# A change to a kernel

A Trainium2 kernel in raw Bass. Each change is traced through the code before it is run; then its result is given, and at the end why.

## The inputs

From the reference program:

~~~python
D_MODEL = 1024
BATCH = 1
SEQ = 512
DEPTH = 1
ATTN_HEADS = 8
ATTN_HEAD_DIM = 64
ATTN_V_DIM = 2 * ATTN_HEAD_DIM
ATTN_QBLOCK = 128
LAMBDA_BASE = 0.8
LAMBDA_SCALE = 0.6
LAMBDA_DECAY = 0.3
NUM_BUCKETS = 32
MAX_DISTANCE = 128
SSM_EXPAND = 2
D_INNER = SSM_EXPAND * D_MODEL
SSM_HEAD_DIM = 64
SSM_HEADS = D_INNER // SSM_HEAD_DIM
SSM_GROUPS = 8
SSM_HEADS_PER_GROUP = SSM_HEADS // SSM_GROUPS
D_STATE = 128
CONV_WIDTH = 4
SSM_CHUNK = 128
CONV_DIM = D_INNER + 2 * SSM_GROUPS * D_STATE
N_BRANCHES = 2
N_EXPERTS = 32
TOP_K = 4
D_EXPERT = D_MODEL
SWIGLU_LIMIT = 7.0
SWIGLU_ALPHA = 1.702
MOE_BLOCK = 128
RMS_EPS = 1e-6
SSM_EPS = 1e-5
Q_COLS = ATTN_HEADS * 2 * ATTN_HEAD_DIM
K_COLS = ATTN_HEADS * 2 * ATTN_HEAD_DIM
V_COLS = ATTN_HEADS * ATTN_V_DIM
Z_COLS = D_INNER
XBC_COLS = CONV_DIM
DT_COLS = SSM_HEADS
GATE_COLS = N_BRANCHES * D_MODEL
IN_COLS = Q_COLS + K_COLS + V_COLS + Z_COLS + XBC_COLS + DT_COLS + GATE_COLS
~~~

The reference program's inputs, by name, type and shape:

~~~text
x: float32 [1, 512, 1024]
g_mix: float32 [1, 1024]
w_in: float32 [1, 1024, 11296]
q_norm_g: float32 [1, 64]
k_norm_g: float32 [1, 64]
lambda_q1: float32 [1, 64]
lambda_k1: float32 [1, 64]
lambda_q2: float32 [1, 64]
lambda_k2: float32 [1, 64]
attn_sub_g: float32 [1, 128]
rel_bias: float32 [32, 8]
w_attn_o: float32 [1, 1024, 1024]
conv_w: float32 [1, 4, 4096]
conv_b: float32 [1, 4096]
dt_bias: float32 [1, 32]
a_log: float32 [1, 32]
d_skip: float32 [1, 32]
ssm_norm_g: float32 [1, 2048]
w_ssm_o: float32 [1, 2048, 1024]
w_out: float32 [1, 1024, 1024]
g_ffn: float32 [1, 1024]
w_router: float32 [1, 1024, 32]
b_router: float32 [1, 32]
w1: float32 [1, 32, 1024, 2048]
b1: float32 [1, 32, 2048]
w2: float32 [1, 32, 1024, 1024]
b2: float32 [1, 32, 1024]
~~~

## The kernel

This version passes the check below. Parts that the changes do not touch are left out, as marked.

~~~python
import math
from contextlib import ExitStack
import numpy as np
import concourse.bass as bass
from concourse import mybir
F32 = mybir.dt.float32
F32R = mybir.dt.float32r
I32 = mybir.dt.int32
U32 = mybir.dt.uint32
ALU = mybir.AluOpType
ACT = mybir.ActivationFunctionType
AX = mybir.AxisListType.X
P = 128
D = 1024
T = 512
KT = D // P
NT = T // P
HEADS = 8
# ... lines 19 to 24 left out
PIECES = 9
MRAW, MSPLIT = 3, 3
TILE_PIECES = 5
GRAW, GSPLIT = 2, 2
# ... lines 29 to 77 left out
RMS_EPS = 1e-6
SSM_EPS = 1e-5
# ... lines 80 to 85 left out
SMALL = {}
# ... lines 87 to 91 left out
N_SMALL = _o
# ... lines 93 to 98 left out
N_CONST = _o
class Signal:
    def __init__(self, sem, per_step=1, unit=1, base=0):
        self.sem, self.per_step, self.unit = sem, per_step, unit
        self.first = base + (1 if unit == 1 else 0)
    def at(self, step, k):
        assert k > 0 or self.first or not isinstance(step, int) or step > 0
        return step * (self.per_step * self.unit) + (k * self.unit + self.first)
# ... lines 107 to 109 left out
class Again:
    def __init__(self, sem, base):
        self.sem, self.base = sem, base
    def at(self, n):
        return self.base + n
class Chain:
    def __init__(self, sem, per_step=0):
        self.sem, self.per_step, self.base, self.n = sem, per_step, 0, 0
# ... lines 118 to 123 left out
        at = self.base + self.n
# ... lines 125 to 132 left out
        self.t, self.size, self.at = tensor, size, 0
    def reset(self, at=0):
        self.at = at
# ... lines 136 to 152 left out
def decoder_layer(nc, x, small, consts, onehot_rows, gffn, rel_bias, par, w_mix, w_dt, w_tail, w_rt, w1, w2, b12,
                  tok_ids, pads, out):
    with ExitStack() as ctx:
# ... lines 156 to 171 left out
        proj_b = bank[0:2]
        s_b = bank[2:4]
        m0_b, m1_b, spare_b, y_b = bank[4:8]
        big = sb("big", [P, 24576])
        big_base = nc.sbuf_base - 4 * 24576
        keep = sb("keep", [P, 23552])
        keep_base = nc.sbuf_base - 4 * 23552
        smalls = sb("smalls", [P, N_SMALL])
        cst = sb("cst", [P, N_CONST])
        eps = sb("eps", [P, 4])
        lam_t = sb("lam_t", [P, HD + 4])
        def sm(name):
            o, w = SMALL[name]
            return smalls[:, o:o + w]
        def cn(name, a=0, n=None):
            o, w = CONST[name]
            return cst[:, o + a:o + (w if n is None else a + n)]
        ident, tri, after, ones, block_ones = cn("ident"), cn("tri"), cn("after"), cn("ones"), cn("block")
        loop_mem, keep_mem = Arena(big, 24576), Arena(keep, 23552)
# ... lines 191 to 193 left out
        attnT = keep_mem.take(HEADS, T)
        ssmT = keep_mem.take(2 * HEADS, T)
        split_mem = Arena(keep, 20480)
        split_mem.reset(12288)
        hT = keep[:, 0:KT * T].rearrange("p (a n) -> p a n", a=KT)
        loop_mem.take(2 * KT, T)
        mraw = loop_mem.take(MRAW, D)
        loop_mark = loop_mem.at
        conv = loop_mem.take(4, T)
        xb = loop_mem.take(NT, 3 * P)
        qk = loop_mem.take(2, T)
        vz = loop_mem.take(NT, VZ)
        aux = sb("aux", [P, 2048])
        aux_base = nc.sbuf_base - 4 * 2048
# ... lines 208 to 216 stand in the diff
        state = ext_mem.take(GW)
        xdt = ext_mem.take(GW)
        xw = ext_mem.take(GW)
        xd = ext_mem.take(GW)
        st = sb("st", [P, 32])
        yn = sb("yn", [P, GW])
        yn_of = (yn[:], sq[:, 1, 0:GW], sq[:, 1, GW:2 * GW], yn[:])
        at_diff = (slice(0, P), slice(P, 3 * P), slice(0, 3 * P), slice(0, T))
        biasT = sb("biasT", [P, GW])
        dT = loop_mem.take(NT, T)
# ... lines 227 to 232 left out
        h_hi, h_lo = parts("h_hi", [P, KT, T], big_base, 0), parts("h_lo", [P, KT, T], big_base, KT * T)
# ... lines 234 to 238 left out
        seg_of = (aux[:, 3 * T:4 * T].rearrange("p (k n) -> p k n", k=2), dT[:, 2:4, 0:2 * P])
        wm_hi = [parts(f"wm_hi{n}", [P, KT, P], base, at) for n, (base, at) in enumerate(spots)]
        wm_lo = [parts(f"wm_lo{n}", [P, KT, P], base, at + D) for n, (base, at) in enumerate(spots)]
        xin = keep[:, 12288:16384]
# ... lines 243 to 247 left out
        consts_in, x_in, wdt_in = sem("consts_in"), [sem(f"x_in{t}") for t in range(NT)], sem("wdt_in")
        ident_in, small_in, dist_in = sem("ident_in"), sem("small_in"), sem("dist_in")
        rms_ready, eps_ready = sem("rms_ready"), sem("eps_ready")
        h_ready, hT_banks, hT_read = sem("h_ready"), sem("hT_banks"), sem("hT_read")
        hhi_ready, hlo_ready = sem("hhi_ready"), sem("hlo_ready")
        pick_in, dtp_ready, dtp_read = sem("pick_in"), sem("dtp_ready"), sem("dtp_read")
# ... lines 254 to 256 left out
        acum_ready, acum_out = Again(dt_read, 2), rows_in[0]
        dist_ready, dist_read, dist_out, lam_ready = sem("dist_ready"), sem("dist_read"), sem("dist_out"), sem("lam_ready")
        piece_in = [sig(f"piece_in{n}", PIECES // MRAW, 16) for n in range(MRAW)]
        phi_ready, plo_ready = sig("phi_ready", PIECES), sig("plo_ready", PIECES)
        bias_in = sig("bias_in", 1, 16)
        proj_done = sig("proj_done", 10)
# ... lines 263 to 284 left out
        ghi_ready, glo_ready, gpiece_used = (sig("ghi_ready", GSTEP), sig("glo_ready", GSTEP),
                                             sig("gpiece_used", GSTEP))
        mixhi_ready, mixlo_ready = sem("mixhi_ready"), sem("mixlo_ready")
        sigm_ready, attn_out_read, ssm_out_read = sig("sigm_ready", 4), sig("attn_out_read", 2), sig("ssm_out_read", 2)
        merged_ready, mhi_ready, mlo_ready = sig("merged_ready", 2), sig("mhi_ready", 2), sig("mlo_ready", 2)
        gffn_in, wrt_in, b12_in = Again(ident_in, 16), Again(wdt_in, 16), Again(small_in, 16)
        res_ready, wout_used, x1_ready = sem("res_ready"), sem("wout_used"), sem("x1_ready")
        x1T_ready, x1T_read, rstd_ready = Again(hT_banks, 2 * NT), Again(hT_read, 2 * NT), Again(rms_ready, NT)
        gw_ready, x1g_ready, h2_ready = Again(hlo_ready, NT), Again(hhi_ready, 2 * NT), Again(h_ready, NT)
        h2_out = [sem(f"h2_out{t}") for t in range(2)]
        logit_ready, mask_ready, pos_ready = sem("logit_ready"), sem("mask_ready"), sem("pos_ready")
        hot_ready, hot_used, table_ready, slots_ready = (sem("hot_ready"), sem("hot_used"), Again(dtp_ready, 1),
                                                         Again(dtp_read, 1))
        iota_ready, route_consts = Chain(sem("iota_ready")), sem("route_consts")
        total_ready, count_ready, order_ready, rank_ready, blocks_ready = (
            Again(dist_ready, 1), Again(cums_ready, 1), Again(dist_read, 1), Again(dt_ready, 1), Again(a_ready, 1))
        wgt_ready, wexp_ready, many_ready, halves_ready = (sem("wgt_ready"), sem("wexp_ready"), sem("many_ready"),
                                                           sem("halves_ready"))
# ... lines 303 to 309 stand in the diff
        ta_ready, ah_ready, al_ready = sig("ta_ready", 2), sig("ah_ready", 2), sig("al_ready", 2)
        sl_ready, u_ready, act_ready, yrow_ready = (sig("sl_ready", 2), sig("u_ready", 2), sig("act_ready", 2),
                                                    sig("yrow_ready", 2))
# ... lines 313 to 316 left out
        gate_first = Again(sums_ready.sem, sums_ready.at(HEADS - 1, 2))
        rows_first, hotf_ready = Again(lam_ready, 2), Again(decays_ready, 3)
# ... lines 319 to 321 left out
        fin_in = [Again(x_in[t], 32) for t in range(NT)]
# ... lines 323 to 326 left out
        mix_hi, mix_lo = parts("mix_hi", [P, 3 * KT, T], big_base, 8192), parts("mix_lo", [P, 3 * KT, T], keep_base, 0)
        mixT = keep[:, 0:12288].rearrange("p (a n) -> p a n", a=3 * KT)
        mergedT = keep[:, 12288:16384].rearrange("p (a n) -> p a n", a=KT)
        merged_lo = parts("merged_lo", [P, KT, T], keep_base, 12288)
        merged_hi = parts("merged_hi", [P, KT, T], big_base, 20480)
        graw = keep[:, 20480:20480 + GRAW * D].rearrange("p (s n) -> p s n", s=GRAW)
        wout_in = (Again(piece_in[0].sem, (HEADS * PIECES // MRAW + 2) * 16),
                   Again(piece_in[1].sem, (HEADS * PIECES // MRAW + 1) * 16),
                   Again(piece_in[2].sem, (HEADS * PIECES // MRAW + 1) * 16))
        wout_third, third_in = keep[:, 22528:22528 + D], Again(dist_out, 32)
# ... lines 337 to 341 left out
        first_raw = keep[:, 12288:12288 + D]
# ... lines 343 to 365 left out
        iota_i, mask, before, total = rt.take(NID).bitcast(I32), rt.take(NT, E), rt.take(NT, E), rt.take(E)
# ... lines 367 to 400 left out
        small_mem = Arena(keep, 20480)
        small_mem.reset(17920 + 2 * P)
        x_s, a_s = small_mem.take(4, P), small_mem.take(4, P)
        b12_raw = keep[:, 20480:20480 + D + 512]
        tok_f, hot_b, hot_s = keep[:, 5632:5632 + T], keep[0:CAP, 6144:6144 + T], keep[:, 9728:9728 + T]
        tok_i = keep[:, 10240:10240 + T].bitcast(I32)
        diag_b, diag_s = (keep[:, at:at + T].rearrange("p (t c) -> p t c", t=NT) for at in (10240, 6144))
        diag_m = keep[:, 12288:12288 + TOPK * P].rearrange("p (k c) -> p k c", k=TOPK)
# ... lines 409 to 418 left out
        with nc.Block() as block:
# ... lines 420 to 428 left out
            def _(sp):
                for n in range(GRAW):
                    sp.sem_inc(graw_in[n].sem, 2 * 16)
# ... lines 432 to 440 stand in the diff
                sp.dma_start(conv.rearrange("p a b -> p (a b)")[0:32, 0:HEADS], rel_bias).then_inc(dist_in, 16)
# ... lines 442 to 447 stand in the diff
                sp.dma_start(par_sb[:], par).then_inc(consts_in, 16)
                o, w = CONST["pick"]
                for n in range(2):
                    sp.dma_start(pick_rows[2 * E * n:2 * E * (n + 1)], consts[0:2 * E, o:o + w]).then_inc(pick_in, 16)
                sp.dma_start(mraw[:, 2], w_mix[0, 2]).then_inc(piece_in[2].sem, 16)
                def load(p):
                    sp.wait_ge(plo_ready.sem, plo_ready.at(0, p - MRAW + 1))
                    sp.dma_start(mraw[:, p % MRAW], w_mix[0, piece_of(p)]).then_inc(piece_in[p % MRAW].sem, 16)
                sp.wait_ge(dist_read, 1)
                sp.dma_start(dist_rows, conv[0:HEADS, 1, 0:GL]).then_inc(dist_out, 16)
                load(3)
                sp.wait_ge(dist_out, 16)
                sp.dma_start(bias_rows, toeplitz(dist_rows)).then_inc(dist_out, 16)
                for p in range(4, 7):
                    load(p)
                sp.wait_ge(dist_out, 32)
# ... lines 464 to 472 left out
                with sp.Fori(0, HEADS - 1) as i:
                    for p in range(PIECES):
                        sp.wait_ge(plo_ready.sem, plo_ready.at(i + 1, p - MRAW + 1))
# ... lines 476 to 485 left out
                for p, m in enumerate(GATES):
                    sp.wait_ge(plo_ready.sem, plo_ready.at(HEADS, p - MRAW + 1))
# ... lines 488 to 493 left out
                sp.wait_ge(proj_done.sem, proj_done.at(HEADS - 1, 10))
# ... lines 495 to 498 left out
            def _(pool):
                prime(pool, seg_ready, xs_ready, gidx_ready, sidx_ready, pickb_ready, picks_ready, *spare_used[0:2])
                pool.wait_ge(decays_ready, 3)
                with pool.Fori(0, HEADS) as i:
# ... lines 503 to 514 left out
                    def make_xs(u):
# ... lines 516 to 524 left out
                        pool.tensor_tensor(xd.rearrange("p (h c) -> p h c", h=HPG), xv,
                                           bcast_inner(smalls[:, bass.ds(h4 + dsk, HPG)], HD),
# ... lines 527 to 533 left out
            def _(act):
                prime(act, sigz_ready, phi_ready, ghi_ready, sigm_ready, mhi_ready, taps_ready, silu_ready, proj_read, root_ready, m0_read, decay_ready, exp_ready, yn_ready,
# ... lines 536 to 538 left out
                ch = act_step
                ch.start(act)
                act.preload_act_table_set("natural_log_exp_and_others")
# ... lines 542 to 549 stand in the diff
                    for half in range(2):
                        act.wait_ge(hT_read, 2 * t + half + 1)
                        r = (slice(None), slice(4 * half, 4 * half + 4), slice(t * P, (t + 1) * P))
                        act.activation(h_hi[r], hT[r], ACT.Copy).then_inc(hhi_ready, 1)
                def split(j, p):
                    act.wait_ge(piece_in[p % MRAW].sem, piece_in[p % MRAW].at(j, p // MRAW + 1))
                    apart(act, eps_ready)
                    if p >= 6:
                        act.wait_ge(proj_done.sem, proj_done.at(j, 0))
                        act.activation(vz_hi[:, (p - 6) * D:(p - 5) * D], mraw[:, p % MRAW], ACT.Copy).then_inc(
                            phi_ready.sem, 1)
                        return
                    if p >= 3:
                        act.wait_ge(proj_done.sem, proj_done.at(j, p - 2))
                    elif not isinstance(j, int) or j > 0:
                        act.wait_ge(proj_done.sem, proj_done.at(j - 1, p + 4))
                    act.activation(wm_hi[p % MSPLIT][:].rearrange("p a b -> p (a b)"), mraw[:, p % MRAW],
                                   ACT.Copy).then_inc(phi_ready.sem, 1)
                def tap(j, n):
                    act.wait_ge(proj_done.sem, proj_done.at(j, n + 1))
                    if n == 3:
                        act.wait_ge(ydiag_ready.sem, ydiag_ready.at(j, 0))
                    elif not isinstance(j, int):
                        act.wait_ge(m0_ready.sem, m0_ready.at(j - 1, 4))
                        if n == 2:
                            act.wait_ge(m1_ready.sem, m1_ready.at(j - 1, 7))
                    apart(act, eps_ready)
                    p0 = j * NPAR
                    act.activation(conv[:, n], proj_b[n % 2][:], ACT.Identity,
# ... lines 579 to 591 stand in the diff
                act.wait_ge(lam_ready, 1)
                ch.link(act.activation(lam_t[:, HD:HD + 2], lam_t[:, HD:HD + 2], ACT.Exp))
# ... lines 594 to 607 stand in the diff
                act.activation(a_all[:], cum[:, 0], ACT.Copy).then_inc(acum_ready.sem, 1)
                act.activation(eacum[:], cum[:, 0], ACT.Exp).then_inc(decays_ready, 1)
                act.activation(wend[:], cum[:, 1], ACT.Exp)
                act.activation(eaend[:], cum[:, 2], ACT.Exp).then_inc(decays_ready, 1)
                act.wait_ge(acum_ready.sem, acum_ready.at(2))
# ... lines 613 to 619 stand in the diff
                def body(i, more):
                    ch.start(act, i)
                    def silu(n):
                        act.wait_ge(conv_ready.sem, conv_ready.at(i, n + 1))
                        act.activation(conv[:, n], conv[:, n], ACT.Silu).then_inc(silu_ready.sem, 1)
                    def squares(n):
                        act.wait_ge(proj_done.sem, proj_done.at(i, 5 + n))
                        act.wait_ge(scores_ready.sem, scores_ready.at(i, 0))
                        act.wait_ge(m1_read.sem, m1_read.at(i, 0))
                        ch.link(act.activation(qk[:, n], proj_b[n][:], ACT.Copy))
                        act.activation(sq[:, n], proj_b[n][:], ACT.Square).then_inc(proj_read.sem, 1)
                    def root(n):
                        act.wait_ge(sums_ready.sem, sums_ready.at(i, n + 1))
                        ch.link(act.activation(sq[:, n], s_b[n][:], ACT.Ln, bias=eps[:, 0:1], scale=1.0 / HD))
                        act.activation(sq[:, n], sq[:, n], ACT.Exp, scale=-0.5).then_inc(root_ready.sem, 1)
                    def take_vz(t):
                        act.wait_ge(proj_done.sem, proj_done.at(i, 7 + t))
# ... lines 637 to 641 left out
                        ch.link(act.activation(vz[:, t], proj_b[t % 2][:, 0:VZ], ACT.Copy))
                        act.activation(ez, proj_b[t % 2][:, P:VZ], ACT.Exp, scale=-1.0).then_inc(proj_read.sem, 1)
# ... lines 644 to 646 left out
                    def take_xb(u):
                        act.wait_ge(m0_ready.sem, m0_ready.at(i, u + 1))
                        act.wait_ge(xs_ready.sem, xs_ready.at(i, 0))
                        act.activation(xb[:, u], m0_b[:, 0:3 * P], ACT.Copy).then_inc(m0_read.sem, 1)
# ... lines 651 to 669 left out
                    def norm_y(u, k):
# ... lines 671 to 675 left out
                        act.activation(yn_of[u], ybuf, ACT.Copy, scale=st[:, 16:17]).then_inc(yn_ready.sem, 1)
# ... lines 677 to 722 left out
                    if more:
                        tap(i + 1, 0)
# ... lines 725 to 728 left out
                    if more:
                        tap(i + 1, 1)
                        take_y(0, 7)
                        split(i + 1, 4)
                    else:
                        take_y(0, 7)
                        act.wait_ge(graw_in[0].sem, graw_in[0].at(0, landed_raw(0, 2)))
                        act.wait_ge(proj_done.sem, proj_done.at(i, 10))
                        act.activation(g_hi[0][:].rearrange("p a b -> p (a b)"), first_raw, ACT.Copy).then_inc(
                            ghi_ready.sem, 1)
                        act.wait_ge(plo_ready.sem, plo_ready.at(HEADS, len(GATES)))
# ... lines 740 to 742 left out
                    if more:
                        tap(i + 1, 2)
                    act.wait_ge(m1_ready.sem, m1_ready.at(i, 8))
                    act.activation(sq[:, 0], m1_b[:], ACT.Square).then_inc(osq_ready.sem, 1)
# ... lines 747 to 751 left out
                    ch.link(act.activation(sq[:, 1], s_b[0][:], ACT.Ln, bias=eps[:, 0:1], scale=1.0 / P))
                    act.activation(sq[:, 1], sq[:, 1], ACT.Exp, scale=-0.5).then_inc(oroot_ready.sem, 1)
                    take_y(2, 9)
                    if more:
                        assert ch.n == ch.per_step, ("links per step", ch.n)
# ... lines 757 to 770 stand in the diff
                    dve.tensor_scalar(xt, xt, st[:, t:t + 1], None, ALU.mult).then_inc(h_ready, 1)
                def take_hT(t):
                    for half in range(2):
                        b = 2 * t + half
                        dve.wait_ge(hT_banks, b + 1)
                        if b == 0:
                            dve.wait_ge(small_in, 16)
                        dve.tensor_tensor(hT[:, 4 * half:4 * half + 4, t * P:(t + 1) * P],
                                          hT_bank(b)[:].rearrange("p (a b) -> p a b", a=4),
                                          bcast_inner(smalls[:, 4 * half:4 * half + 4], P), ALU.mult).then_inc(hT_read, 1)
                def low(t):
                    r = (slice(None), slice(None), slice(t * P, (t + 1) * P))
                    dve.wait_ge(hhi_ready, 2 * (t + 1))
                    dve.tensor_tensor(h_lo[r], hT[r], h_hi[r].bitcast(F32), ALU.subtract).then_inc(hlo_ready, 1)
                def split(j, p):
                    dve.wait_ge(phi_ready.sem, phi_ready.at(j, p + 1))
                    if p >= 6:
                        c = slice((p - 6) * D, (p - 5) * D)
                        hi, lo = vz_hi[:, c], vz_lo[:, c]
                    else:
                        hi, lo = (w[p % MSPLIT][:].rearrange("p a b -> p (a b)") for w in (wm_hi, wm_lo))
                    dve.tensor_tensor(lo, mraw[:, p % MRAW], hi.bitcast(F32), ALU.subtract).then_inc(plo_ready.sem, 1)
                def taps(j, n):
                    dve.wait_ge(taps_ready.sem, taps_ready.at(j, n + 1))
                    for s in (1, 2, 3):
                        w = par_sb[:, bass.ds(j * NPAR + (4 * n + 3 - s), 1)]
                        ins = dve.scalar_tensor_tensor(out=conv[:, n, s:T], in0=proj_b[n % 2][:, 0:T - s],
                                                       scalar=w, in1=conv[:, n, s:T], op0=ALU.mult, op1=ALU.add)
# ... lines 799 to 820 stand in the diff
                ch.link(dve.tensor_tensor_reduce(lam_t[:, 0:HD], sm("lq1"), sm("lk1"), 1.0, 0.0, ALU.mult, ALU.add,
# ... lines 822 to 828 stand in the diff
                dve.wait_ge(lam_ready, 2)
                ch.link(dve.tensor_tensor(eps[:, 2:3], lam_t[:, HD + 1:HD + 2], lam_t[:, HD:HD + 1], ALU.subtract))
# ... lines 831 to 836 stand in the diff
                ch.link(dve.tensor_scalar(a_all[:], dtv[:], -1.0, None, ALU.mult))
                ch.link(dve.tensor_scalar(eaend[:], dtv[:], 0.0, None, ALU.max))
                dve.tensor_tensor(wend[:], dtv[:], a_all[:], ALU.max).then_inc(dt_read, 1)
                dve.wait_ge(dt_read, 2)
# ... lines 841 to 852 stand in the diff
                def body(i, more):
                    ch.start(dve, i)
# ... lines 855 to 861 left out
                    def masked_cb(u):
                        dve.wait_ge(m1_ready.sem, m1_ready.at(i, 2 * u + 1))
                        dve.wait_ge(mix_ready.sem, mix_ready.at(i, u))
                        dve.tensor_tensor(cbm, m1_b[:, 0:P], tri, ALU.mult).then_inc(m1_read.sem, 1)
                    def logits(u):
# ... lines 867 to 872 left out
                        for m in range(2):
                            if n > near:
                                dve.tensor_scalar(L[:, m, 0:n - near], s_b[m][:, 0:n - near],
                                                  far[:, bass.ds(i, 1)], None, ALU.add)
                            ins = dve.tensor_tensor(L[:, m, n - near:n], s_b[m][:, n - near:n],
# ... lines 878 to 880 left out
                        ch.link(dve.tensor_reduce(st[:, 8:10], L[:, :, 0:n], AX, ALU.max))
                        dve.tensor_scalar(st[:, 8:10], st[:, 8:10], -1.0, None, ALU.mult).then_inc(max_ready.sem, 1)
# ... lines 883 to 887 left out
                    def make_diff(u, k):
                        n, to = (u + 1) * P, diff[:, at_diff[u]]
# ... lines 890 to 894 left out
                        dve.scalar_tensor_tensor(out=to, in0=L[:, 1, 0:n], scalar=st[:, 13:14],
                                                 in1=to, op0=ALU.mult, op1=ALU.add).then_inc(
# ... lines 897 to 961 left out
                    if more:
                        taps(i + 1, 0)
# ... lines 964 to 968 left out
                    if more:
                        taps(i + 1, 1)
                        split(i + 1, 4)
                        taps(i + 1, 2)
                    else:
# ... lines 974 to 977 left out
                        for n, p in enumerate(MIX_ORDER[0:MIX_EARLY]):
                            rows_ = (slice(None), slice(2 * p, 2 * p + 2))
# ... lines 980 to 983 left out
                    dve.scalar_tensor_tensor(out=attnT[:, bass.ds(i, 1), :].rearrange("p a b -> p (a b)"),
                                             in0=m1_b[:], scalar=sm("subg"), in1=sq[:, 1], op0=ALU.mult,
# ... lines 986 to 988 left out
                    if more:
                        assert ch.n == ch.per_step, ("links per step", ch.n)
# ... lines 991 to 1002 stand in the diff
                    for k in range(4):
                        c = t * D + (4 * half + k) * P
                        ins = pe.transpose(hT_bank(b)[:, k * P:(k + 1) * P], xin[:, c:c + P], ident)
                    ins.then_inc(hT_banks, 1)
                pe.wait_ge(dist_in, 32)
                rb = conv.rearrange("p a b -> p (a b)")[0:32, 0:HEADS]
# ... lines 1009 to 1017 stand in the diff
                            k = r * NT + j
                            ins = pe.matmul(m0_b[j * SSM_H:(j + 1) * SSM_H, :], wdt[:, k], hT[:, k],
                                            start=(r == 0), stop=(r == KT // NT - 1))
                    ins.then_inc(dtp_ready, 1)
                def sum_dt():
                    pe.wait_ge(pick_in, 32)
                    pe.wait_ge(dtp_read, 1)
                    for t in range(NT):
                        ins = pe.matmul(m1_b[:, t * SSM_H:(t + 1) * SSM_H], diff[:, t * P:(t + 1) * P], pick_rows[:],
# ... lines 1027 to 1041 left out
                def project(j, n, k0=0, k1=KT):
                    if k0 == 0:
                        free_proj(j, n)
                        pe.wait_ge(plo_ready.sem, plo_ready.at(j, n + 1))
                    hi, lo = wm_hi[n % MSPLIT], wm_lo[n % MSPLIT]
                    to = (*proj_b, spare_b, y_b)[n] if isinstance(j, int) and j == HEADS else proj_b[n % 2]
                    for k in range(k0, k1):
                        for w, h in ((hi, h_hi), (hi, h_lo), (lo, h_hi)):
                            ins = pe.matmul(to[:], w[:, k], h[:, k], start=(k == 0 and w is hi and h is h_hi),
# ... lines 1051 to 1072 stand in the diff
                        free_proj(i, 6 + t)
                        pe.wait_ge(plo_ready.sem, plo_ready.at(i, PIECES))
                        hi, lo = (w[:].rearrange("p (a b) -> p a b", a=KT) for w in (vz_hi, vz_lo))
                        for k in range(KT):
                            for h, w in ((h_hi, hi), (h_hi, lo), (h_lo, hi)):
                                ins = pe.matmul(proj_b[t % 2][:, 0:VZ], h[:, k, t * P:(t + 1) * P], w[:, k],
                                                start=(k == 0 and h is h_hi and w is hi),
                                                stop=(k == KT - 1 and h is h_lo))
                        ins.then_inc(proj_done.sem, 1)
                    def turn_xb(u):
# ... lines 1083 to 1085 left out
                        for n in range(3):
                            ins = pe.transpose(m0_b[:, n * P:(n + 1) * P], conv[:, n, u * P:(u + 1) * P], ident)
                        ins.then_inc(m0_ready.sem, 1)
                    def sum_squares(n):
# ... lines 1090 to 1093 left out
                        pe.matmul(s_b[n][:], block_ones, sq[:, n], start=True, stop=True).then_inc(sums_ready.sem, 1)
                    def scores(u):
# ... lines 1096 to 1100 left out
                        for m in range(2):
                            r = slice(m * HD, (m + 1) * HD)
                            ins = pe.matmul(s_b[m][:, 0:n], qk[r, 0, u * P:(u + 1) * P], qk[r, 1, 0:n], start=True,
                                            stop=True)
                        ins.then_inc(scores_ready.sem, 1)
                    def cb(u):
# ... lines 1107 to 1110 left out
                        pe.matmul(m1_b[:, 0:P], conv[:, 2, c], conv[:, 3, c], start=True, stop=True).then_inc(
                            m1_ready.sem, 1)
                    def y_and_state(u):
# ... lines 1114 to 1124 left out
                        if u < NT - 1:
                            pe.wait_ge(m1_read.sem, m1_read.at(i, 2 * u + 1))
                            pe.matmul(m1_b[:, P:P + GW], xb[:, u, 2 * P:3 * P], xw, start=True, stop=True).then_inc(
# ... lines 1128 to 1187 left out
                    pe.matmul(s_b[0][:], ones, sq[:, 0], start=True, stop=True).then_inc(osum_ready.sem, 1)
# ... lines 1189 to 1233 left out
            def _(sp):
# ... lines 1235 to 1252 left out
                for t in range(NT):
                    if t:
                        sp.wait_ge(glo_ready.sem, glo_ready.at(0, N + 7 - t))
                    sp.dma_start(x1_buf[:, t], x_rows[t * P:(t + 1) * P, :]).then_inc(x_in[t], 16)
                sp.wait_ge(gpiece_used.sem, gpiece_used.at(0, N))
                sp.wait_ge(mlo_ready.sem, mlo_ready.at(0, KT))
                sp.dma_start(wrt_sb.rearrange("p a b -> p (a b)"), w_rt).then_inc(wrt_in.sem, 16)
                sp.dma_start(gcol, gffn[0:1, :].rearrange("a (k p) -> p (a k)", p=P),
                             allow_slow_non_contiguous=True).then_inc(wrt_in.sem, 16)
                sp.dma_start(gffn_sb, gffn).then_inc(gffn_in.sem, 16)
                for n in range(SPLIT):
                    sp.dma_start(first[n], w1[0, n]).then_inc(first_in[n].sem, 16)
                sp.wait_ge(y_filled, 16 * HEADS)
                sp.wait_ge(glo_ready.sem, glo_ready.at(0, N + KT))
                for n in range(2):
                    r = slice(2 * E * n, 2 * E * n + E)
                    sp.dma_start(b12_raw[r, :].rearrange("e (a n) -> e a n", a=3), b12.rearrange(
                        "e (a h n) -> e a h n", a=3, h=2)[:, :, n, :]).then_inc(b12_in.sem, 16)
# ... lines 1271 to 1371 left out
            def _(pe):
                def piece(i, m, to, x, start, stop):
                    pe.wait_ge(glo_ready.sem, glo_ready.at(i, piece_count(i, m)))
                    hi, lo = g_hi[m % GSPLIT], g_lo[m % GSPLIT]
# ... lines 1376 to 1450 left out
                def positions(t):
                    pe.wait_ge(mask_ready, t + 1)
                    to = bank[6][:, (NT + t) * E:(NT + t + 1) * E]
                    if t:
                        pe.matmul(to, ones, mask[:, 0] if t == 1 else before[:, t], start=True, stop=False)
                    pe.matmul(to, tri, mask[:, t], start=(t == 0), stop=True).then_inc(pos_ready, 1)
# ... lines 1457 to 1561 left out
                def gate_up_b(u, s, n, first=False):
# ... lines 1563 to 1565 left out
                    hi, lo = x_hi[:, n], x_lo[:, n]
# ... lines 1567 to 1582 left out
                def down_b(u, s, n):
                    pe.wait_ge(lo_ready, u + 1)
                    for k in (2 * n, 2 * n + 1):
                        hi, lo = a_hi[:, k], a_lo[:, k]
# ... lines 1587 to 1722 left out
            def _(act):
                def split(i, m):
                    act.wait_ge(proj_done.sem, proj_done.at(HEADS, len(GATES)))
                    act.wait_ge(graw_in[m % GRAW].sem, graw_in[m % GRAW].at(i, landed_raw(i, m)))
                    act.activation(g_hi[m % GSPLIT][:].rearrange("p a b -> p (a b)"), graw[:, m % GRAW],
                                   ACT.Copy).then_inc(ghi_ready.sem, 1)
# ... lines 1729 to 1752 left out
                def body(i):
                    for j in range(2):
                        m = j * TILE_PIECES
                        for g in range(2):
                            act.wait_ge(attn_out_read.sem if g == 0 else ssm_out_read.sem,
                                        (attn_out_read if g == 0 else ssm_out_read).at(i, j))
                            if isinstance(i, int) and i == 0:
                                of = (spare_b, y_b)[g] if j == 0 else bank[g]
                                act.wait_ge(proj_done.sem, proj_done.at(HEADS, GATES.index(m + g) + 1))
# ... lines 1762 to 1808 left out
                def split(j, kind, p):
                    of, i = PLACE[kind][p]
                    assert of == "B"
                    split_at(b_unit(j, i), (KT + i) % SPLIT, slot_of(j, kind, p), landed(j, kind, p))
# ... lines 1813 to 1877 left out
                for n in range(SPLIT):
                    act.wait_ge(first_in[n].sem, first_in[n].at(16))
# ... lines 1880 to 1908 left out
            def _(dve):
                def split(i, m):
                    dve.wait_ge(ghi_ready.sem, ghi_ready.at(i, piece_count(i, m)))
                    if isinstance(i, int) and i * GSTEP + m >= KT * TILE_PIECES:
                        k = i * GSTEP + m - KT * TILE_PIECES
                        hi, lo = wout_hi[k][:], wout_lo[k][:]
                    else:
                        hi, lo = (w[m % GSPLIT][:].rearrange("p a b -> p (a b)") for w in (g_hi, g_lo))
                    of = wout_raw(m)[0] if isinstance(i, int) and i == KT // 2 else graw[:, m % GRAW]
                    dve.tensor_tensor(lo, of, hi.bitcast(F32), ALU.subtract).then_inc(glo_ready.sem, 1)
# ... lines 1919 to 1968 left out
                def residual(t):
                    dve.wait_ge(x_in[t], 32)
# ... lines 1971 to 2025 left out
                dve.wait_ge(wrt_in.sem, wrt_in.at(32))
# ... lines 2027 to 2029 left out
                dve.wait_ge(b12_in.sem, b12_in.at(32))
# ... lines 2031 to 2034 left out
                for t in range(1, NT):
# ... lines 2036 to 2038 left out
                    else:
                        take_x1T(t, (0,))
                        dve.wait_ge(hot_used, NT - 1)
                        table_out(bank[7][0:CAP, 0:1], slice(0, 1), rows_first.sem)
                        take_x1T(t, (1,))
                        dve.wait_ge(gffn_in.sem, gffn_in.at(16))
# ... lines 2045 to 2075 left out
                def split(j, kind, p):
                    of, i = PLACE[kind][p]
                    assert of == "B"
                    split_at(b_unit(j, i), (KT + i) % SPLIT, slot_of(j, kind, p))
                def low(b, hi, lo, ready, done, first=False):
                    for half in range(2):
                        k = slice(4 * half, 4 * half + 4)
                        dve.wait_ge(ready.sem, ready.at(b, half + 1))
                        dve.tensor_tensor(lo[:, k, 0:CAP], turned(half, first), hi[:, k, 0:CAP].bitcast(F32),
                                          ALU.subtract).then_inc(done.sem, 1)
# ... lines 2086 to 2131 left out
                def step_s(j, more):
                    take_act_b(j)
                    if not more:
# ... lines 2135 to 2138 left out
                        dve.tensor_tensor(diag_b, bcast_mid(ident, NT), bcast_inner(share_b, P), ALU.mult).then_inc(hot_last, 1)
                        dve.tensor_tensor(diag_s, bcast_mid(ident, NT), bcast_inner(share_s, P), ALU.mult).then_inc(hot_last, 1)
# ... lines 2141 to 2204 left out
                table_out(picked[0:CAP, 0], slice(0, E), slots_ready.sem)
# ... lines 2206 to 2295 left out
            def _(pool):
# ... lines 2297 to 2312 left out
                def scatter_b(b, at, n):
# ... lines 2314 to 2317 left out
                    pool.indirect_dma_start(y_tok, bass.IndirectOffsetOnAxis(ap=yb_idx[:, 0:1], axis=0), y_rows, None,
                                            bounds_check=T * TOPK - 1, oob_is_err=False).then_inc(yout_b.sem, 16)
                def scatter_s(b, e):
# ... lines 2321 to 2325 left out
                    pool.indirect_dma_start(y_half, bass.IndirectOffsetOnAxis(ap=ys_idx[:, 0:1], axis=0), y_s, None,
                                            bounds_check=2 * T * TOPK - 1, oob_is_err=False).then_inc(yout_s.sem, 16)
# ... lines 2328 to 2371 left out
                pool.wait_ge(gffn_in.sem, gffn_in.at(16))
# ... lines 2373 to 2399 left out
                pool.iota(tok_i, [[1, T]], base=0, channel_multiplier=0).then_inc(cols_ready, 1)
# ... lines 2401 to 2445 left out
def lay_out(i):
# ... lines 2447 to 2455 left out
    small = np.concatenate([parts[n] for n in SMALL], axis=1)
# ... lines 2457 to 2466 left out
    taps = np.concatenate([np.asarray(i["conv_w"][0]), np.asarray(i["conv_b"])])
# ... lines 2468 to 2483 left out
    consts, onehot, ids, pads = constants()
# ... lines 2485 to 2500 left out
~~~

## The check

Each version is built for the chip and then run in the instruction-level simulator with its race detector on. The run must end, and the outputs must be finite and agree with the reference within bounds. A version can fail by a data race, a semaphore race, a deadlock, NaN or inf, wrong values, a read of memory that it has not written, or a refusal by the build. The simulator fills memory that was never written with NaN and refuses most reads of bytes that still belong to an earlier tile. The race detector takes semaphore waits and drains, with what follows from them, as order. Queue order serves between TensorE's matmuls and transposes, except in the row-tile case below; on another engine it does not order a compute instruction's write after an earlier compute instruction's read, whatever the distance. It also counts as data races, when nothing orders them, two engines on one PSUM bank and 32-partition quadrant, reads included; two matmuls from different row tiles of one tiling mode into one bank and quadrant; and two Pool instructions in which different Q7 cores both read or both write the same 16 partitions, the cores being counted from each operand's start partition. A wait on an engine's compute instruction covers its earlier compute instructions. Most reads of SBUF or PSUM bytes last written under another tensor's name are refused, padding included.

## Change 1, to the kernel above

~~~diff
--- before.py
+++ after.py
@@ -208,9 +208,11 @@
         aux_mem = Arena(aux, 2048)
         L = aux_mem.take(2, T)
         diff = aux_mem.take(T)
+        warm_w, warm_x = aux[:, 0:P], aux[:, P:P + T]
         ext_mem = Arena(keep, 23552)
         ext_mem.reset(23552 - 3 * KT * P)
         sqx = keep[:, 23552 - 3 * KT * P:23552 - 3 * KT * P + D]
+        sqx_dve = keep[:, 23552 - 3 * KT * P + D:23552 - 3 * KT * P + 2 * D]
         sq = ext_mem.take(2, T)
         decay = ext_mem.take(HPG, P)
         mix = ext_mem.take(HPG, P)
@@ -303,7 +305,7 @@
         ovhot_ready, ovhot_used, ovtable_ready, over_ready = (sem("ovhot_ready"), sem("ovhot_used"),
                                                               sem("ovtable_ready"), sem("over_ready"))
         raw_in = [sem(f"raw_in{n}") for n in range(RAW)]
-        first_in = [Again(consts_in, 64), Again(pick_in, 32), Again(dist_in, 32)]
+        first_in = [Again(consts_in, 80), Again(pick_in, 32), Again(dist_in, 32)]
         hi_ready, lo_ready, b_used, s_used = sem("hi_ready"), sem("lo_ready"), sem("b_used"), sem("s_used")
         gather_b, gather_s = sig("gather_b", 1, 16), sig("gather_s", 1, 16)
         tx_ready, xh_ready, xl_ready = sig("tx_ready", 2), sig("xh_ready", 2), sig("xl_ready", 2)
@@ -432,9 +434,9 @@
                 def x_tile(t):
                     sp.dma_start(xin[:, t * D:(t + 1) * D], x_rows[t * P:(t + 1) * P, :]).then_inc(x_in[t], 16)
                 x_tile(0)
+                sp.dma_start(cst[:, 0:P], consts[:, 0:P]).then_inc(ident_in, 16)
                 x_tile(1)
-                sp.dma_start(cst[:, 0:P], consts[:, 0:P]).then_inc(ident_in, 16)
-                sp.dma_start(smalls[:], small).then_inc(small_in, 16)
+                sp.dma_start(smalls[:, 0:KT], small[:, 0:KT]).then_inc(small_in, 16)
                 x_tile(2)
                 x_tile(3)
                 sp.dma_start(mraw[:, 0], w_mix[0, 0]).then_inc(piece_in[0].sem, 16)
@@ -442,6 +444,7 @@
                 sp.dma_start(conv[0:32, 2, 0:GL], onehot_rows).then_inc(dist_in, 16)
                 sp.dma_start(dT.rearrange("p a b -> p (a b)")[:, 0:KT * SSM_H], w_dt).then_inc(wdt_in, 16)
                 sp.dma_start(mraw[:, 1], w_mix[0, 1]).then_inc(piece_in[1].sem, 16)
+                sp.dma_start(smalls[:, KT:N_SMALL], small[:, KT:N_SMALL]).then_inc(consts_in, 16)
                 sp.dma_start(cst[:, P:2 * P], consts[:, P:2 * P]).then_inc(consts_in, 16)
                 sp.dma_start(cst[:, 2 * P:4 * P], consts[:, 2 * P:4 * P]).then_inc(consts_in, 16)
                 sp.dma_start(cst[:, 4 * P:N_CONST], consts[:, 4 * P:N_CONST]).then_inc(consts_in, 16)
@@ -542,8 +545,9 @@
                 def mean_square(t):
                     act.wait_ge(x_in[t], 16)
                     ch.link(act.activation(sqx, xin[:, t * D:(t + 1) * D], ACT.Square, accum_out=st[:, t:t + 1]))
-                    if t == 0:
-                        act.wait_ge(eps_ready, 1)
+                    root_x(t)
+                def root_x(t):
+                    act.wait_ge(eps_ready, 3 if t == 1 else 2)
                     ch.link(act.activation(st[:, t:t + 1], st[:, t:t + 1], ACT.Ln, bias=eps[:, 0:1], scale=1.0 / D))
                     act.activation(st[:, t:t + 1], st[:, t:t + 1], ACT.Exp, scale=-0.5).then_inc(rms_ready, 1)
                 def high(t):
@@ -579,13 +583,13 @@
                                    scale=par_sb[:, bass.ds(p0 + (4 * n + 3), 1)],
                                    bias=par_sb[:, bass.ds(p0 + (16 + n), 1)]).then_inc(taps_ready.sem, 1)
                 mean_square(0)
-                mean_square(1)
+                root_x(1)
                 mean_square(2)
+                mean_square(3)
                 high(0)
-                mean_square(3)
                 high(1)
+                split(0, 0)
                 high(2)
-                split(0, 0)
                 high(3)
                 split(0, 1)
                 split(0, 2)
@@ -594,14 +598,15 @@
                 act.activation(ez[:, 0:SSM_H], sm("a_log"), ACT.Exp).then_inc(lam_ready, 1)
                 act.wait_ge(hT_banks, 2 * NT)
                 act.wait_ge(dist_read, 1)
-                act.wait_ge(consts_in, 64)
+                act.wait_ge(consts_in, 80)
                 tap(0, 0)
                 split(0, 3)
+                act.wait_ge(dist_out, 16)
+                tap(0, 1)
                 act.wait_ge(dt_read, 1)
                 ch.link(act.activation(eacum[:], wend[:], ACT.Exp, scale=-1.0))
                 act.activation(eacum[:], eacum[:], ACT.Ln, bias=1.0).then_inc(dt_read, 1)
-                act.wait_ge(dist_out, 16)
-                tap(0, 1)
+                tap(0, 2)
                 split(0, 4)
                 act.wait_ge(cums_ready, 1)
                 cum = y_b[:, 0:384].rearrange("p (k c h) -> p k c h", k=3, c=NT)
@@ -613,7 +618,6 @@
                 act.activation(acum_t, spare_b[:, 0:P], ACT.Copy).then_inc(acum_ready.sem, 1)
                 act.wait_ge(acum_ready.sem, acum_ready.at(3))
                 act.dma_start(acum_rows, acum_t).then_inc(acum_out.sem, 16)
-                tap(0, 2)
                 split(0, 5)
                 ch.end()
                 ch = act_loop
@@ -757,14 +761,20 @@
                 steps_of_mixer(act, body)
             @block.vector
             def _(dve):
+                dve.memset(aux[:, 0:P + T], 1.0).then_inc(eps_ready, 1)
+                dve.memset(eps[:, 0:1], RMS_EPS)
+                dve.memset(eps[:, 1:2], SSM_EPS).then_inc(eps_ready, 1)
                 prime(dve, plo_ready, glo_ready, mlo_ready, conv_ready, z_ready, qk_ready, m1_read, logits_ready, max_ready, diff_ready, cbm_ready,
                       mix_ready, y_read, y_ready, attn_out_read, ssm_out_read, merged_ready, xl_ready,
                       al_ready, u_ready, act_ready, us_ready, acts_ready)
                 dve.sem_inc(glo_ready.sem, len(GATES))
                 ch = dve_step
                 ch.start(dve)
-                dve.memset(eps[:, 0:1], RMS_EPS)
-                dve.memset(eps[:, 1:2], SSM_EPS).then_inc(eps_ready, 1)
+                def square_x(t):
+                    dve.wait_ge(x_in[t], 16)
+                    xt = xin[:, t * D:(t + 1) * D]
+                    dve.tensor_tensor_reduce(sqx_dve, xt, xt, 1.0, 0.0, ALU.mult, ALU.add, st[:, t:t + 1]).then_inc(
+                        eps_ready, 1)
                 def scale_x(t):
                     dve.wait_ge(rms_ready, t + 1)
                     xt = xin[:, t * D:(t + 1) * D]
@@ -799,22 +809,23 @@
                         if s < 3:
                             ch.link(ins)
                     ins.then_inc(conv_ready.sem, 1)
+                square_x(1)
                 scale_x(0)
                 scale_x(1)
                 take_hT(0)
                 scale_x(2)
                 take_hT(1)
-                low(0)
                 scale_x(3)
                 take_hT(2)
+                take_hT(3)
+                low(0)
                 low(1)
-                take_hT(3)
+                split(0, 0)
                 low(2)
-                split(0, 0)
                 low(3)
-                dve.wait_ge(dtp_ready, 1)
-                dve.tensor_copy(diff, m0_b[:]).then_inc(dtp_read, 1)
+                split(0, 1)
                 dve.wait_ge(dist_ready, 1)
+                dve.wait_ge(consts_in, 80)
                 ch.link(dve.tensor_copy(conv[0:HEADS, 1, 0:GL], s_b[0][0:HEADS, 0:GL]))
                 ch.link(dve.tensor_copy(far[:], s_b[1][:, 0:HEADS]))
                 dve.memset(conv[0:HEADS, 1, 256:GL], NEG).then_inc(dist_read, 1)
@@ -822,7 +833,8 @@
                                                  lam_t[:, HD:HD + 1]))
                 dve.tensor_tensor_reduce(lam_t[:, 0:HD], sm("lq2"), sm("lk2"), 1.0, 0.0, ALU.mult, ALU.add,
                                          lam_t[:, HD + 1:HD + 2]).then_inc(lam_ready, 1)
-                split(0, 1)
+                dve.wait_ge(dtp_ready, 1)
+                dve.tensor_copy(diff, m0_b[:]).then_inc(dtp_read, 1)
                 split(0, 2)
                 ch.link(dve.tensor_scalar(sm("qg"), sm("qg"), HD ** -0.5, None, ALU.mult))
                 ch.link(dve.tensor_scalar(sm("subg"), sm("subg"), 1.0 - LAMBDA_INIT, None, ALU.mult))
@@ -831,6 +843,8 @@
                 ch.link(dve.tensor_scalar(eps[:, 2:3], eps[:, 2:3], -LAMBDA_INIT, None, ALU.add))
                 taps(0, 0)
                 split(0, 3)
+                dve.wait_ge(consts_in, 80)
+                taps(0, 1)
                 dve.wait_ge(dt_ready, 1)
                 dproj = m1_b[:, 0:NT * SSM_H].rearrange("p (c h) -> p c h", c=NT)
                 ch.link(dve.tensor_tensor(dtv[:], dproj, bcast_mid(sm("dt_bias"), NT), ALU.add))
@@ -841,12 +855,10 @@
                 ch.link(dve.tensor_tensor(dtv[:], eaend[:], eacum[:], ALU.add))
                 ch.link(dve.tensor_tensor(a_all[:], dtv[:], bcast_mid(ez[:, 0:SSM_H], NT), ALU.mult))
                 dve.tensor_scalar(a_all[:], a_all[:], -1.0, None, ALU.mult).then_inc(a_ready, 1)
-                dve.wait_ge(consts_in, 64)
-                taps(0, 1)
+                taps(0, 2)
                 split(0, 4)
                 dve.wait_ge(decays_ready, 2)
                 dve.tensor_tensor(wend[:], wend[:], dtv[:], ALU.mult).then_inc(decays_ready, 1)
-                taps(0, 2)
                 split(0, 5)
                 ch.end()
                 ch = dve_loop
@@ -991,12 +1003,20 @@
                 steps_of_mixer(dve, body)
             @block.tensor
             def _(pe):
+                pe.wait_ge(eps_ready, 1)
+                for n in range(8):
+                    pe.matmul(s_b[0][:], warm_w, warm_x, start=True, stop=True)
                 prime(pe, proj_done, sums_ready, m0_ready, m1_ready, scores_ready, ydiag_ready, osum_ready,
                       gpiece_used, tx_ready, ta_ready, txs_ready, tas_ready)
                 pe.sem_inc(gpiece_used.sem, len(GATES))
                 pe.wait_ge(ident_in, 16)
+                def keep_warm(to, n):
+                    for _ in range(n):
+                        pe.matmul(to[:, 0:P], ident, ident, start=True, stop=True)
                 for b in range(2 * NT):
                     t, half = b // 2, b % 2
+                    if half == 0 and t >= 2:
+                        keep_warm(s_b[0], 3)
                     pe.wait_ge(h_ready, t + 1)
                     if b >= 6:
                         pe.wait_ge(hT_read, b - 5)
@@ -1009,9 +1029,32 @@
                 pe.matmul(s_b[0][0:HEADS, 0:GL], rb, conv[0:32, 2, 0:GL], start=True, stop=True)
                 pe.matmul(s_b[1][:, 0:HEADS], conv[0:32, 2, 0:1].to_broadcast([32, P]), rb,
                           start=True, stop=True).then_inc(dist_ready, 1)
-                pe.wait_ge(hT_read, 2 * NT)
+                pe.wait_ge(hT_read, 2 * NT - 1)
+                keep_warm(m1_b, 2)
+                def project_first():
+                    half = (slice(0, T // 2), slice(T // 2, T))
+                    def products(w, h, r, start=False, stop=False):
+                        for k in range(KT):
+                            ins = pe.matmul(proj_b[0][:, half[r]], w[:, k], h[:, k, half[r]],
+                                            start=(start and k == 0), stop=(stop and k == KT - 1))
+                        return ins
+                    hi, lo = wm_hi[0], wm_lo[0]
+                    pe.wait_ge(hhi_ready, NT)
+                    pe.wait_ge(phi_ready.sem, phi_ready.at(0, 1))
+                    products(hi, h_hi, 0, start=True)
+                    keep_warm(m1_b, 3)
+                    pe.wait_ge(hlo_ready, NT // 2)
+                    products(hi, h_lo, 0)
+                    pe.wait_ge(hhi_ready, 2 * NT)
+                    products(hi, h_hi, 1)
+                    pe.wait_ge(plo_ready.sem, plo_ready.at(0, 1))
+                    products(lo, h_hi, 0)
+                    products(lo, h_hi, 1)
+                    pe.wait_ge(hlo_ready, NT)
+                    products(hi, h_lo, 1, stop=True).then_inc(proj_done.sem, 1)
                 def project_dt():
                     pe.wait_ge(wdt_in, 16)
+                    pe.wait_ge(hT_read, 2 * NT)
                     wdt = dT.rearrange("p a b -> p (a b)")[:, 0:KT * SSM_H].rearrange("p (k h) -> p k h", k=KT)
                     for r in range(KT // NT):
                         for j in range(NT):
@@ -1051,22 +1094,22 @@
                                             stop=(k == KT - 1 and w is lo))
                     if k1 == KT:
                         ins.then_inc(proj_done.sem, 1)
+                project_first()
                 project_dt()
-                pe.wait_ge(hlo_ready, NT)
-                project(0, 0)
+                project(0, 1)
                 sum_dt()
-                project(0, 1)
+                project(0, 2)
+                project(0, 3, 0, KT // 4)
                 pe.wait_ge(a_ready, 1)
-                pe.wait_ge(consts_in, 64)
+                pe.wait_ge(consts_in, 80)
                 av = a_all[:].rearrange("p c h -> p (c h)")
                 for n, m in enumerate((tri, after, ones)):
                     ins = pe.matmul(y_b[:, n * P:(n + 1) * P], m, av, start=True, stop=True)
                 ins.then_inc(cums_ready, 1)
-                project(0, 2, 0, KT // 4)
+                project(0, 3, KT // 4, KT // 2)
                 pe.wait_ge(acum_ready.sem, acum_ready.at(1))
                 pe.transpose(spare_b[:, 0:P], av, ident).then_inc(acum_ready.sem, 1)
-                project(0, 2, KT // 4, KT)
-                project(0, 3)
+                project(0, 3, KT // 2, KT)
                 pe.wait_ge(decays_ready, 3)
                 def body(i, more):
                     def project_vz(t):
~~~

### Trace

1. Hunks in order.
- `warm_w`, `warm_x`: new views of `aux[:, 0:640]`; `sqx_dve`: new view of `keep`.
- `first_in[0]` base 64 → 80.
- SP: ident load moved up; `smalls` split into `0:KT` (`small_in`) and the rest (`consts_in`).
- ACT: `root_x`, waits on `eps_ready` 2 or 3; prologue reordered; `consts_in` 80; `tap(0,1)`, `tap(0,2)` moved earlier.
- DVE: `aux` memset, eps memsets moved to the top, `square_x(1)`; prologue reordered; `diff` copy later; `taps(0,1)`, `taps(0,2)` earlier.
- PE: warm-up matmuls into `s_b[0]`; `keep_warm` into `s_b[0]` and `m1_b`; `hT_read` wait 8 → 7; `project_first`; projections reordered.

2. `eps_ready`. DVE raises it to 1 (aux memset), 2 (second eps memset), 3 (`square_x(1)`), all from one queue. PE waits 1; ACT waits 2 for t=0,2,3 and 3 for t=1. The wait on 2 covers the earlier `eps[:, 0:1]` memset. The body of `apart(act, eps_ready)` is left out. `warm_w`/`warm_x` are read under `aux` after the memset wrote columns 0:640.

3. `consts_in`. Five DMAs now: smalls rest, three `cst`, `par_sb`; 5×16 = 80, and every printed wait on it in the prologue is 80. `first_in[0]` base 80 agrees. `small_in` still has one DMA, so `b12_in` base 16 holds. Does anything read `smalls[:, 8:]` early? `take_hT` reads columns 0:8 only. `lq1`, `lk1`, `qg`, `subg` follow the new DVE `wait_ge(consts_in, 80)`. ACT reads `sm("a_log")` after `lam_ready` 1, raised by DVE after that wait.

4. `sqx_dve` is `keep[21504:22528]`, `sqx` is `20480:21504`; disjoint. `ext_mem`: `sq` 20480:21504, `decay` 21504:22016, `mix` from 22016. These are loop buffers, written behind `decays_ready` 3, which DVE raises far after `square_x`. `xin` tile 1: `square_x(1)` reads it, `scale_x(1)` overwrites it after `rms_ready` 2, which follows `eps_ready` 3. `st[:, 1]` and `st[:, 0]` are different bytes. Closed.

5. `aux` reuse. PE reads 0:640 in the warm-up; `diff` is 1024:1536, disjoint. `L` (0:1024) is written in the loop, after waits on later PE instructions such as `hT_banks`, which cover the warm-up.

6. Which banks are `hT_bank(b)`? The definition is left out. The printed `if b >= 6: pe.wait_ge(hT_read, b - 5)` shows six banks in rotation: b=6 reuses b=0's bank, b=7 reuses b=1's. The passing code writes `s_b[0]` and `s_b[1]` (dist matmuls) straight after the b loop with no `hT_read` wait; the last wait there was `hT_read` 2, with reads b=2..7 outstanding. So `s_b` is not among the banks of b=2..7, which span all six. The six are therefore the other banks: `proj_b[0]`, `proj_b[1]`, `m0_b`, `m1_b`, `spare_b`, `y_b`. `keep_warm(s_b[0], 3)` thus touches no hT bank, and DVE reads `s_b[0]` only after `dist_ready`, which covers it.

7. The lowered wait `hT_read` ≥ 7 leaves DVE's read of `hT_bank(7)` (same bank as b=1) outstanding. PE then writes `m1_b` (`keep_warm`) and `proj_b[0]`. The first `products` waits `hhi_ready` 4, i.e. `high(1)`, which follows `hT_read` 4, and `phi_ready.at(0,1)`, ACT's `split(0,0)`; neither covers `hT_read` 8. The wait `hlo_ready` 2 does: `low(0)` and `low(1)` come after `take_hT(3)` on DVE. So the exposed writes are both `keep_warm(m1_b)` calls and `products(hi, h_hi, 0)`. A conflict needs `hT_bank(1)` to be `m1_b` or `proj_b[0]`. In the natural orders (`proj_b[0], proj_b[1], m0...` gives `proj_b[1]`; `m0, m1, ...` gives `m1_b`) it can go either way. The printed lines do not fix the order, and no finding rests on it.

8. `project_first` accumulation in `proj_b[0]`. One `start=True`, at k=0 of half 0. The Trainium skill, PSUM — Partial Sum Buffer, states that this clears the bits of the whole bank, and that later groups on disjoint columns overwrite where bits are clear. Half 1's first matmul (columns 256:512) overwrites, the rest add. `keep_warm` starts in another bank. Operand waits: half 0 is tokens t=0,1: `hhi` 4, `hlo` 2; half 1: `hhi` 8, `hlo` 4; `lo` after `plo_ready.at(0,1)`. All six products are present.

9. Deadlock, first part. ACT `mean_square(3)` precedes `high(0)`; DVE `scale_x(3)` needs only `rms_ready` 4. `low(0)`, `low(1)` need `high(0)`, `high(1)`; DVE `split(0,0)` needs ACT `split(0,0)`, behind `high(1)`; `high(2)`, `high(3)` need `take_hT(2)`, `take_hT(3)`, earlier on DVE. No cycle.

10. Deadlock, second part. PE: `project_dt` → `dtp_ready`; `project(0,1)` needs `plo` 2 (DVE `split(0,1)`, before the `dtp_ready` wait); `sum_dt` needs `dtp_read`. `project(0,2)` needs `plo` 3 and `free_proj` (left out; bank 0 is read by `tap(0,0)`/`taps(0,0)`, which wait on nothing later). ACT `split(0,3)` needs `load(3)` and `proj_done` 1. `tap(0,1)` needs `proj_done` 2; DVE `taps(0,1)` then waits `dt_ready`, raised by `sum_dt`. ACT exp after `dt_read` 1; `tap(0,2)` needs `project(0,2)`. `project(0,3,0,2)` needs `plo` 4 and bank 1 freed by `taps(0,1)`, both before `a_ready`. ACT `split(0,4)` waits `proj_done` 2 and `load(4)` (`plo` 2, behind `dist_out` 16). `split(0,5)` waits `proj_done` 3. All reachable.

11. Moved `tap(0,2)` writes `conv[:, 2]`, which held `onehot_rows` read by PE's dist matmuls; `proj_done` 3 comes from later PE instructions and covers them. `tap(0,1)` writes `conv[:, 1]` after `dist_out` 16, the DMA that reads it. SP's later use at `dist_out` 32 concerns `bias_rows`.

12. `split(0,3)` writes `wm_hi[0]` after `proj_done` 1, now raised by `project_first`'s last matmul, which covers its reads. `m1_b`: `keep_warm` precedes `sum_dt` on the PE queue, DVE reads after `dt_ready`. `m0_b`: `project_dt` keeps `hT_read` 8. `y_b`, `spare_b` writes come later. `project(0,3)` runs k=0,1, then 2,3, then 4..7, with `start` only at k=0; interleaved starts go to `y_b` and `spare_b`.

13. Same-engine neighbours. DVE copy of `s_b[1]` and ACT have no shared bank. ACT `tap(0,1)` reads `proj_b[1]`, DVE `taps(0,1)` reads it after `taps_ready` 2; ACT `tap(0,2)` reads `proj_b[0]` after `proj_done` 3. `lam_t[:, 0:HD]` writes are chained as before. `eacum` and `wend` keep their `dt_read` waits. `mean_square(2)` and `(3)` rewrite `sqx` behind linked instructions. Row tiles: the dist matmuls use 32 rows from partition 0 after full-array matmuls, no second row tile of one mode.

14. Weighing. Counts, moved reads and wait cycles all close on printed lines. The riskiest new access is the PE write to `m1_b` and `proj_b[0]` after `pe.wait_ge(hT_read, 2 * NT - 1)`: that line covers reads b=0..6, and `pe.wait_ge(hlo_ready, NT // 2)` covers b=7 only afterwards. It is a race only if b=7 sits in one of those two banks, which the printed lines do not show. The forecast is a pass, with a bank race as the remaining risk.

Verdict before the run: it passes the check (chance of passing: 66 in 100).

### Result

The version passed the check. It also gave the right result on a Trainium2 chip.

## Why change 1 passed

A near version failed with a semaphore race:

~~~text
SemaphoreRace: DVE (I-1267) waits for semaphore $107 small_in >= 16, which can be met by SP (I-100) (incremented it to 16) and also by SP (I-108) (incremented it to 32): on hardware the wait may pass after either.
~~~

From that version to this one (the hunks that bear on the fault; 4 others are left out):

~~~diff
--- before.py
+++ after.py
@@ -290,5 +290,5 @@
         sigm_ready, attn_out_read, ssm_out_read = sig("sigm_ready", 4), sig("attn_out_read", 2), sig("ssm_out_read", 2)
         merged_ready, mhi_ready, mlo_ready = sig("merged_ready", 2), sig("mhi_ready", 2), sig("mlo_ready", 2)
-        gffn_in, wrt_in, b12_in = Again(ident_in, 16), Again(wdt_in, 16), Again(small_in, 32)
+        gffn_in, wrt_in, b12_in = Again(ident_in, 16), Again(wdt_in, 16), Again(small_in, 16)
         res_ready, wout_used, x1_ready = sem("res_ready"), sem("wout_used"), sem("x1_ready")
         x1T_ready, x1T_read, rstd_ready = Again(hT_banks, 2 * NT), Again(hT_read, 2 * NT), Again(rms_ready, NT)
@@ -306,5 +306,5 @@
                                                               sem("ovtable_ready"), sem("over_ready"))
         raw_in = [sem(f"raw_in{n}") for n in range(RAW)]
-        first_in = [Again(consts_in, 64), Again(pick_in, 32), Again(dist_in, 32)]
+        first_in = [Again(consts_in, 80), Again(pick_in, 32), Again(dist_in, 32)]
         hi_ready, lo_ready, b_used, s_used = sem("hi_ready"), sem("lo_ready"), sem("b_used"), sem("s_used")
         gather_b, gather_s = sig("gather_b", 1, 16), sig("gather_s", 1, 16)
@@ -445,5 +445,5 @@
                 sp.dma_start(dT.rearrange("p a b -> p (a b)")[:, 0:KT * SSM_H], w_dt).then_inc(wdt_in, 16)
                 sp.dma_start(mraw[:, 1], w_mix[0, 1]).then_inc(piece_in[1].sem, 16)
-                sp.dma_start(smalls[:, KT:N_SMALL], small[:, KT:N_SMALL]).then_inc(small_in, 16)
+                sp.dma_start(smalls[:, KT:N_SMALL], small[:, KT:N_SMALL]).then_inc(consts_in, 16)
                 sp.dma_start(cst[:, P:2 * P], consts[:, P:2 * P]).then_inc(consts_in, 16)
                 sp.dma_start(cst[:, 2 * P:4 * P], consts[:, 2 * P:4 * P]).then_inc(consts_in, 16)
@@ -826,5 +826,5 @@
                 split(0, 1)
                 dve.wait_ge(dist_ready, 1)
-                dve.wait_ge(small_in, 32)
+                dve.wait_ge(consts_in, 80)
                 ch.link(dve.tensor_copy(conv[0:HEADS, 1, 0:GL], s_b[0][0:HEADS, 0:GL]))
                 ch.link(dve.tensor_copy(far[:], s_b[1][:, 0:HEADS]))
~~~

The place most open to a break was the split of the `smalls` load into two DMAs. `take_hT` has `dve.wait_ge(small_in, 16)` before it reads `smalls[:, 0:KT]`. In the near version both halves raised `small_in` with no wait between them. The message names that: the DVE wait I-1267 for `small_in >= 16` could be met by I-100 (to 16) or I-108 (to 32), and the `0:KT` load and the `KT:N_SMALL` load are the two early DMAs printed on `small_in` there.

The rule comes from the message. The Trainium skill, DMA: Bandwidth & Descriptors, agrees: when two DMAs in flight share a semaphore, the later one's engine completions can fill the count before the earlier one has landed. On a chip `take_hT` could then read stale columns (not run).

The line that keeps this version right is `sp.dma_start(smalls[:, KT:N_SMALL], small[:, KT:N_SMALL]).then_inc(consts_in, 16)`. `small_in` keeps one early DMA, so 16 means that DMA landed, and `Again(small_in, 16)` matches. `consts_in` carries five early DMAs: the rest of `smalls`, three `cst` loads, `par_sb`; 5 × 16 = 80. Every printed wait on it in the prologue asks for the full 80, which only all five can meet, and `Again(consts_in, 80)` carries that base on. `dve.wait_ge(consts_in, 80)` stands ahead of the reads of `sm("lq1")` and `sm("qg")`.

The trace in hindsight. Step 3 decided it: five DMAs, 5 × 16 = 80, `small_in` left with one early DMA. It checked counts without stating why a partial wait on a shared semaphore can be unsafe. Step 6 is false in one premise. In the earlier code PE's `pe.wait_ge(h_ready, t + 1)` at t=3 waits on `scale_x(3)`, which follows `take_hT(1)` on DVE and so covers reads b=0..3. Only b=4..7 were outstanding, not b=2..7, so that argument does not exclude `s_b` from the six banks. That `keep_warm(s_b[0], 3)` hits no unread bank rests on the pass.

Steps 6 and 7 rested on the left-out `hT_bank`; step 6 inferred six banks from `b - 5`. Steps 2 and 10 rested on the left-out `apart` and `free_proj`.

The pass with the race detector on settles step 7's doubt for the check: the writes to `m1_b` and `proj_b[0]` after `pe.wait_ge(hT_read, 2 * NT - 1)` were not reported against the read of `hT_bank(7)`, so that bank is likely another. Step 14 ranked this doubt first; the near version broke at step 3's lines.

To carry over. When one load is split into two DMAs, check each wait on the semaphore they raise: it must count every DMA on it whose increment is ordered neither after the wait nor after the increments that the wait counts. Then recount every wait and `Again` base on a semaphore that gained a DMA.
